# A change to a kernel

A Trainium2 kernel in Tile. Each change is traced through the code before it is run; then its result is given, and at the end why.

## The inputs

From the reference program:

~~~python
D_MODEL = 1024
BATCH = 1
SEQ = 512
DEPTH = 2
GRID_W = 64
CTX_LEN = 256
HEAD_DIM = 64
GROUP_WIDTH = D_MODEL // 4
D_MIX = 4 * GROUP_WIDTH
BLOCK = 128
WINDOW = 128
A_HEADS = GROUP_WIDTH // HEAD_DIM
A_KV = A_HEADS // 2
B_HEADS = GROUP_WIDTH // HEAD_DIM
B_KV = B_HEADS // 2
C_HEADS = GROUP_WIDTH // HEAD_DIM
C_DK = HEAD_DIM
C_DV = HEAD_DIM
C_CHUNK = 128
M_HEADS = GROUP_WIDTH // HEAD_DIM
M_HEADDIM = HEAD_DIM
M_GROUPS = 2
M_DSTATE = 128
M_CONV = 3
M_CHUNK = 128
M_WIDTH = M_HEADS * M_HEADDIM
CONV_CH = M_WIDTH + 2 * M_GROUPS * M_DSTATE
D_FF = 4 * D_MODEL
ROPE_BASE = 10000.0
EPS = 1e-6
SPLIT_SIZES = (
    A_HEADS * HEAD_DIM, A_KV * HEAD_DIM, A_KV * HEAD_DIM,
    B_HEADS * HEAD_DIM, B_KV * HEAD_DIM, B_KV * HEAD_DIM,
    C_HEADS * C_DK, C_HEADS * C_DK, C_HEADS * C_DV, C_HEADS * C_DV,
    4 * C_HEADS,
    M_WIDTH, M_WIDTH, M_GROUPS * M_DSTATE, M_GROUPS * M_DSTATE,
    2 * M_HEADS,
)
N_IN = int(sum(SPLIT_SIZES))
~~~

The reference program's inputs, by name, type and shape:

~~~text
x: float32 [1, 512, 1024]
c: float32 [1, 1024]
ctx: float32 [1, 256, 1024]
c_ctx: float32 [1024]
w_ada: float32 [2, 1024, 6144]
b_ada: float32 [2, 6144]
g_norm1: float32 [2, 1024]
g_norm2: float32 [2, 1024]
w_in: float32 [2, 1024, 3096]
sink_a: float32 [2, 4]
g_q_b: float32 [2, 64]
g_k_b: float32 [2, 64]
b_igate: float32 [2, 2, 4]
b_fgate: float32 [2, 2, 4]
g_mlstm: float32 [2, 256]
conv_w: float32 [2, 3, 768]
conv_b: float32 [2, 768]
a_log: float32 [2, 2, 4]
dt_bias: float32 [2, 2, 4]
d_skip: float32 [2, 4]
g_ssm: float32 [2, 256]
w_out: float32 [2, 1024, 1024]
w_ff1: float32 [2, 1024, 4096]
w_ff2: float32 [2, 4096, 1024]
g_final: float32 [1024]
~~~

## The kernel

This version passes the check below. Parts that the changes do not touch are left out, as marked.

~~~python
from contextlib import ExitStack
import concourse.bass as bass
import concourse.tile as tile
from concourse import mybir
from concourse._compat import with_exitstack
F32 = mybir.dt.float32
F32R = mybir.dt.float32r
I32 = mybir.dt.int32
BF16 = mybir.dt.bfloat16
AF = mybir.ActivationFunctionType
ALU = mybir.AluOpType
AX = mybir.AxisListType
PSUM = bass.MemoryType.PSUM
DRAM = bass.MemoryType.DRAM
P = 128
NL = 512
NX = 256
NT = NX + NL
NJ = NT // P
DEPTH = 2
EPS = 1e-6
BIG = 1e30
C_BADA, C_G1, C_G2, C_CW, C_CB, C_GM, C_GS, C_GB, C_GF = 0, 48, 56, 64, 82, 88, 90, 92, 94
NPC = 102
R_SINK, R_GATE, R_ALOG, R_DSK = 0, 4, 28, 36
NPR = 40
K_ID, K_LE, K_GE, K_HI, K_CV = 0, 128, 256, 384, 386
# ... lines 28 to 35 stand in the diff
    nc = tc.nc
    V, S, G, TE, SY = nc.vector, nc.scalar, nc.gpsimd, nc.tensor, nc.sync
    sb = ctx.enter_context(tc.tile_pool(name="sb", bufs=1))
    ps = ctx.enter_context(tc.tile_pool(name="ps", bufs=1, space=PSUM))
    dr = ctx.enter_context(tc.tile_pool(name="dr", bufs=1, space=DRAM))
    cnt = [0]
    def T(shape, dt=F32, tag=None, bufs=1, name=None):
        cnt[0] += 1
        nm = f"{name or tag}_{cnt[0]}"
        return sb.tile(list(shape), dt, tag=tag or nm, bufs=bufs, name=nm)
    slots = [0]
    def k6(role, shape, dt=F32, name="k6"):
        return T(shape, dt, f"k6_{slots[0][role]}", 1, name)
    def k3(shape, dt=F32R, name="k3"):
        return T(shape, dt, "k3", 16, name)
    def k4(shape, dt=F32, name="k4"):
        return T(shape, dt, "k4", 4, name)
    def ta(shape, dt=F32, name="ta"):
        return T(shape, dt, "ta", 5, name)
    def tf(shape, dt=F32, name="tf"):
        return T(shape, dt, "tf", 3, name)
    def th_(shape, dt=F32, name="th"):
        return T(shape, dt, "th", 4, name)
    def sm(shape, tag, dt=F32, bufs=1):
        return T(shape, dt, "s_" + tag, bufs, tag)
    def pt(shape, tag, bufs):
        cnt[0] += 1
        return ps.tile(list(shape), F32, tag=tag, bufs=bufs, name=f"{tag}_{cnt[0]}")
    def bulk(shape=(P, 512)):
        return pt(shape, "bulk", 2)
    def mx(shape=(P, 512)):
# ... lines 67 to 74 stand in the diff
            kw["bias"] = bias
        if accum is not None:
            kw["accum_out"] = accum
        return S.activation(o, i, f, scale=scale, **kw)
    def tt(o, a, b, op):
        return V.tensor_tensor(o, a, b, op)
    def ts(o, a, s1, s2_, op0, op1=None):
        if op1 is None:
            return V.tensor_scalar(o, a, s1, None, op0)
# ... lines 84 to 92 stand in the diff
    def bc(ap, shape, axis=-1):
        return ap.unsqueeze(len(ap.shape) if axis == -1 else axis).to_broadcast(list(shape))
    cs = T((P, NCST), name="cst")
    cc = sm((P, 8, 2), "cc")
# ... lines 97 to 105 stand in the diff
    mkn = T((P, P), BF16, name="mkn")
    pcs, prs, mods = [], [], []
    for l in range(DEPTH):
        pcs.append(T((P, NPC), name="pcol"))
        prs.append(T((P, NPR), name="prow"))
        mods.append(T((P, 2, 48), name="mod"))
# ... lines 112 to 115 left out
    act(sth, cc, AF.Tanh, scale=0.5)
    ts(sil, cc, 0.5, None, ALU.mult)
    stt(sil, sth, 1.0, sil, ALU.add, ALU.mult)
    silr = sm((P, 8, 4), "silr", F32R)
    V.tensor_copy(silr[:, :, 0:2], sil)
    tt(silr[:, :, 2:4], sil, silr[:, :, 0:2].bitcast(F32), ALU.subtract)
    sil2 = sm((P, 8, 4), "sil2")
    V.memset(sil2, 0.0)
    V.tensor_copy(sil2[:, :, 0:2], sil)
    V.tensor_copy(idb, ident)
# ... lines 126 to 142 stand in the diff
        v = sm((P, 24), "rv", bufs=2)[:, 0:n]
        y = sm((P, 24), "ry", bufs=2)[:, 0:n]
        w = sm((P, 24), "rw", bufs=2)[:, 0:n]
        ts(v, src, scale, eps, ALU.mult, ALU.add)
        ts(y.bitcast(I32), v.bitcast(I32), -0.5, float(0x5F3759DF), ALU.mult, ALU.add)
        for it in range(3):
            tt(w, y, y, ALU.mult)
            stt(w, w, -0.5, v, ALU.mult, ALU.mult)
# ... lines 151 to 157 stand in the diff
    raw_roles = [0, 1, 2, 4, 5, 6, 7, 8]
    def ada_first(i, cb):
        pt_ = s2()
        o, oc = pt_[0:4, 0, 0:256], pt_[:, 1, 0:4].rearrange("p (m v) -> p m v", v=2)
# ... lines 162 to 168 stand in the diff
            else:
                raw = k6(raw_roles[(2 * i + kh) % 8], (P, 4, 256), name="adaw")
                SY.dma_start(raw, wada[0, cb, kh])
                raws = [raw]
                rk = [raw[:, k, :] for k in range(4)]
            if mode == "D":
# ... lines 175 to 191 stand in the diff
            mm(oc[:, m, :], row[:, m * P:(m + 1) * P], cs[0:4, K_CV:K_CV + 2])
        tt(mods[0][:, :, 2 * cb:2 * cb + 2], oc.rearrange("p m v -> p v m"),
           pcs[0][:, C_BADA + 2 * cb:C_BADA + 2 * cb + 2].unsqueeze(1).to_broadcast([P, 2, 2]), ALU.add)
    ada_jobs = [(0, cb, (0, 1)) for cb in range(8, 24)]
    ada_jobs += [(1, cb, (0, 1) if cb < 8 else (0,)) for cb in range(24)]
    ada_state = {"i": 0, "pend": []}
    def ada_finish(keep=0):
        while len(ada_state["pend"]) > keep:
            l, cb, vs, accs = ada_state["pend"].pop(0)
# ... lines 201 to 207 stand in the diff
        i = ada_state["i"]
        ada_finish(keep)
        if i >= len(ada_jobs):
            return
        l, cb, vs = ada_jobs[i]
        with ExitStack() as st:
# ... lines 214 to 228 stand in the diff
                        if k > 0:
                            G.tensor_tensor(accs[vi], accs[vi], dst, ALU.add)
        ada_state["pend"].append((l, cb, vs, accs))
        ada_state["i"] = i + 1
    def feat(W, m, acts, sl):
        o = bulk((P, sl.stop - sl.start))
        ms = slice(m * P, (m + 1) * P)
        n = len(W)
        for k in range(n):
            h, lo = W[k]
            ah, al = acts[k]
            mm(o, h[:, ms], ah[:, sl], k == 0, False)
            mm(o, h[:, ms], al[:, sl], False, False)
            mm(o, lo[:, ms], ah[:, sl], False, k == n - 1)
        return o
    def tok_group(W, j, acts, n):
        o = bulk((P, n))
        js = slice(j * P, (j + 1) * P)
        for k in range(8):
            h, lo = W[k]
            ah, al = acts[k]
            mm(o, ah[:, js], h, k == 0, False)
            mm(o, ah[:, js], lo, False, False)
            mm(o, al[:, js], h, False, k == 7)
        return o
# ... lines 254 to 278 stand in the diff
        return s
    def norm_chunk(xv, sl, s, sh, row, h, lo, pool=False):
        t = ta((P, sl.stop - sl.start), name="xn")
        stt(t, xv, s, row, ALU.mult, ALU.mult)
        if pool:
            act(t, t, AF.Identity, bias=sh)
            act(h[:, sl], t, AF.Copy)
            G.tensor_tensor(lo[:, sl], t, h[:, sl].bitcast(F32), ALU.subtract)
            return
        act(h[:, sl], t, AF.Identity, bias=sh)
        stt(lo[:, sl], t, sh, h[:, sl].bitcast(F32), ALU.add, ALU.subtract)
    class Stream:
        def __init__(self):
            self.gen, self.credit, self.total = None, 0.0, 0.0
        def start(self, granules, total):
            assert self.gen is None
            self.gen, self.credit, self.total = self._run(granules), 0.0, total
        def _run(self, granules):
            nxt = granules[0][0]()
            for i, (_, groups) in enumerate(granules):
                W, nxt = nxt, None
                for gi, g in enumerate(groups):
                    if gi == PREF and i + 1 < len(granules):
                        nxt = granules[i + 1][0]()
                    yield from g(W)
                if nxt is None and i + 1 < len(granules):
# ... lines 305 to 310 stand in the diff
                except StopIteration:
                    self.gen = None
            if self.gen is None:
                self.credit = 0.0
        def flush(self):
            self.fill(1e9)
    stream = Stream()
    fill = stream.fill
    def g_feat(m, acts, sl, evac):
        def run(W):
            n = sl.stop - sl.start
            o = bulk((P, n))
            ms = slice(m * P, (m + 1) * P)
# ... lines 324 to 349 left out
    def g_do(f, t=0.05):
        def run(W):
            f()
            yield t
        return run
    xspill = dr.tile([P, 8, NL], F32, name="xspill")
    for l in range(DEPTH):
        slots[0] = MAPS[l]
        need = l < DEPTH - 1
        pc_, pr_, md = pcs[l], prs[l], mods[l]
# ... lines 360 to 378 stand in the diff
                s = norm_scale(l, v, C_G1, 8)
                for c in range(8):
                    norm_chunk(xr[c // 2][:, c % 2, sl], sl, s[:, c:c + 1], md[:, v, c:c + 1], row, *hs[c], pool=True)
# ... lines 382 to 390 stand in the diff
        def rotate(pp, g, a, rp):
            qs = tf((P, NL), name="qs")
            for b in range(4):
# ... lines 394 to 403 left out
        def put_q(src, eo, sl):
            E, O = eo[:, 0, sl], eo[:, 1, sl]
# ... lines 406 to 425 left out
        def attend_s(a, kv, j):
# ... lines 427 to 490 left out
            R = th_((P, P), name="R")
            V.tensor_copy(R.rearrange("p (e v) -> p e v", e=2), bc(den, (P, 2, 64)))
            return a, kv, j, blocks, Ps, R
        def attend_v(st, yt, mid, f):
# ... lines 495 to 524 left out
            tm = th_((P, P), name="tm")
            act(tm[0:64], pv[64:128, 0:P], AF.Copy)
            act(tm[64:128], pv[0:64, P:256], AF.Copy)
# ... lines 528 to 534 stand in the diff
            cur = [attend_s(a, *units[0])]
            fill(first)
            for i, (kv, j) in enumerate(units):
                st = cur[0]
                def mid():
                    if i + 1 < len(units):
# ... lines 541 to 546 stand in the diff
        VS = {a: k6(r, (P, 2, NJ, P), F32R, name="VS") for a, r in (("A", 4), ("B", 5))}
        for j in first_tok:
            o = tok_group(W, j, hs, 256)
# ... lines 550 to 553 left out
        W = granule(G_ABK, 0)
        khl["A"] = [k6(r, (P, 2, NT), F32R, name="KHL") for r in (6, 7)]
        pl = feat(W, 0, hs, LAT)
        put_k(rotate(pl, None, tf((P, NL), name="ra"), rp), khl["A"], LAT)
        put_k(feat(W, 0, hs, CTX), khl["A"], CTX)
        W = granule(G_AQ)
# ... lines 560 to 579 left out
        def gates():
# ... lines 581 to 599 left out
            ts(X[:, :, 0:8], u[:, :, 0:8], -1.0, None, ALU.mult)
            stt(X[:, :, 8:16], u[:, :, 8:16], -1.0, an.unsqueeze(1).to_broadcast([P, NJ, 8]), ALU.mult, ALU.mult)
            yield
# ... lines 603 to 609 stand in the diff
            tt(aS, GT[:, :, 0:8], cum[:, :, 0:8], ALU.subtract)
            R = th_((P, P), name="R")
            G.memset(R, 0.0)
            for d in range(2):
                V.tensor_copy(R[:, d * 32:d * 32 + 24].rearrange("p (j h) -> p j h", h=4), aS[:, :, d::2])
                V.tensor_copy(R[:, 64 + d * 32:88 + d * 32].rearrange("p (j h) -> p j h", h=4), cum[:, :, 8 + d::2])
            yield
            rt = bulk((P, P))
# ... lines 618 to 625 stand in the diff
            mm(me_ps[:, 24:48], RS[:, 0:1].to_broadcast([P, P]), cs[:, K_ID + 32:K_ID + 56])
            ME = sm((P, NJ, 8), "ME")
            for d in range(2):
# ... lines 629 to 672 left out
        t_lat, t_ctx, t_tok = 5.12, 2.56, 2.56
# ... lines 674 to 678 left out
            def run(o):
                if zs_[0] is None:
                    zs_[0] = k6(1, (P, NJ, 256), name="zs")
                tt(GT[:, j, :], o[:, 0:24], pr_[:, R_GATE:R_GATE + 24], ALU.add)
                if j in out_tok:
                    th = tf((P, 256), name="thz")
                    act(th, o[:, 24:280], AF.Tanh, scale=0.5)
                    stt(zs_[0][:, j, :], th, 1.0, o[:, 24:280], ALU.add, ALU.mult)
            return run
        def ev_conv(i, m, sl):
            def run(pp):
# ... lines 690 to 694 left out
                stt(uu[:, 1:n], pp[:, 0:n - 1], cwh[:, c:c + 1], uu[:, 1:n], ALU.mult, ALU.add)
                stt(uu[:, 0:n - 1], pp[:, 1:n], cwh[:, 12 + c:13 + c], uu[:, 0:n - 1], ALU.mult, ALU.add)
                th = tf((P, n), name="thd")
# ... lines 698 to 704 stand in the diff
            for m in range(2):
                for sl in ([LAT, CTX] if need or i < 2 else [LAT]):
                    gs.append(g_feat(m, hs, sl, ev_conv(i, m, sl)))
# ... lines 708 to 716 stand in the diff
        stream.flush()
        for _ in gsteps:
            pass
# ... lines 720 to 722 left out
        def ev_v(j):
            def run(o):
                if "v1" not in kv_t:
                    kv_t["v1"] = k6(0, (P, NJ, 4, 65), name="v1")
                    G.memset(kv_t["v1"][:, :, :, 64:65], 1.0)
                act(kv_t["v1"][:, j, :, 0:64], o.rearrange("p (h v) -> p h v", v=64), AF.Copy)
            return run
        def ev_c(name, role, m, sl, scale):
            def run(o):
                if name not in kv_t:
                    kv_t[name] = k6(role, (P, 2, NT), name=name)
                act(kv_t[name][:, m, sl], o, AF.Copy, scale=scale)
            return run
        grs = [(lambda: granule(G_CV), [g_tok(j, hs, 256, ev_v(j)) for j in first_tok] + [astep]),
               (lambda: granule(G_CK), [g_feat(m, hs, sl, ev_c("kT", 2, m, sl, 1.0)) for m in range(2) for sl in (LAT, CTX)] + [astep]),
# ... lines 738 to 743 stand in the diff
        for j in range(NJ):
            for src, dst, e in ((fX, xtok, 0), (fB, btok, 1)):
                xp = mx((P, 256))
# ... lines 747 to 756 left out
        for st in range(5):
# ... lines 758 to 780 left out
        raws = [d_raw(out_tok[0])]
# ... lines 782 to 821 left out
        yD = k6(4, (P, 2, NT), name="yD")
        for j in out_tok:
            js = slice(j * P, (j + 1) * P)
            ts(zs[:, j, :], zs[:, j, :], ssD[:, j:j + 1], None, ALU.mult)
            yp = mx((P, 256))
            for m in range(2):
# ... lines 828 to 835 stand in the diff
        kB = k6(1, (P, NT), name="kB")
        qB = k6(7, (P, 2, NT), name="qB")
        rp = load_rope()
        def ev_o(j):
            return lambda o: act(tho[:, j, :], o, AF.Tanh, scale=0.5)
        def norm_b(dst, sl, g, sqs):
            def run(pp):
                sq = tf((P, sl.stop - sl.start), name="bsq")
                act(sq, pp, AF.Square)
                if sl is LAT:
                    rotate(pp, g, dst, rp)
                else:
                    act(dst, pp, AF.Copy, scale=g)
                sqs.append(sq)
            return run
        def rms_b(sl, sqs, use):
            def run():
                sq = sqs.pop()
                nj = (sl.stop - sl.start) // P
                kc = bulk((P, nj, 2))
                for i in range(nj):
                    mm(kc[:, i, :], sq[:, i * P:(i + 1) * P], cs[:, K_HI:K_HI + 2])
                kr = sm((P, 8), "kr", bufs=2)[:, 0:2 * nj]
                rsq(kr, kc.rearrange("p j h -> p (j h)"), 1.0 / 64.0, EPS)
                use(kr, nj)
            return run
        def use_k(sl):
            def run(kr, nj):
                R = tf((P, nj, P), name="kR")
                V.tensor_copy(R.rearrange("p j (h v) -> p (j h) v", v=64), bc(kr, (P, 2 * nj, 64)))
                kRs.append(R)
            return run
        def apply_k(sl):
            def run():
                R = kRs.pop()
                n = sl.stop - sl.start
                kw = bulk((P, n))
                for i in range(n // P):
                    TE.transpose(kw[:, i * P:(i + 1) * P], R[:, i, :], ident)
                tt(kB[:, sl], kB[:, sl], kw, ALU.mult)
            return run
        def use_q(m, sl):
            def run(kr, nj):
                j0 = sl.start // P
                ts(rq[:, j0:j0 + nj, 2 * m:2 * m + 2], kr.rearrange("p (j h) -> p j h", h=2), 0.125, None, ALU.mult)
            return run
        kRs, sqk, sqq = [], [], []
        grs = [(lambda: granule(G_CO), [g_tok(j, hs, 256, ev_o(j)) for j in out_tok] + [astep])]
# ... lines 884 to 891 left out
        for sl in (CTX, LAT):
            gs.append(g_do(rms_b(sl, sqk, use_k(sl)), 0.5))
            gs.append(g_do(apply_k(sl), 0.5))
# ... lines 895 to 900 stand in the diff
            kp = mx((P, 256))
            for m in range(2):
                TE.transpose(kp[:, m * P:(m + 1) * P], kT[:, m, j * P:(j + 1) * P], ident)
# ... lines 904 to 908 left out
        for st in range(5):
# ... lines 910 to 934 left out
        for ji, j in enumerate(out_tok):
# ... lines 936 to 952 left out
            fill(2 * fC_)
            num = s2()
            for e in range(2):
# ... lines 956 to 983 stand in the diff
            yn = tho[:, j, :].rearrange("p (h v) -> p h v", v=64)
            G.tensor_tensor(yn, yn, bc(ssC[:, 4 * j:4 * j + 4], (P, 4, 64)), ALU.mult)
            yp = mx((P, 256))
            for m in range(2):
# ... lines 988 to 996 stand in the diff
            put_k(kB[:, sl], khl["B"], sl)
        for m in range(2):
# ... lines 999 to 1093 stand in the diff
        def ffn2(b, at):
            sls = segs_out if need else (HALVES if b == 7 else [LAT])
            def part(W, cb, sl):
                for m in range(2):
                    n = sl.stop - sl.start
                    pp = bulk() if n == NL or b == 7 else mx((P, n))
                    pp = pp[:, 0:n]
                    ms = slice(m * P, (m + 1) * P)
                    for k in range(4):
                        h, lo = W[k]
# ... lines 1104 to 1130 left out
    for sl in HALVES:
        row = rms_row(lambda c: xr[c // 2][:, c % 2, sl], 256)
# ... lines 1133 to 1138 left out
def _arrange(inputs):
# ... lines 1140 to 1142 left out
    def feat(t):
        return t.T.reshape(8, 128, -1).transpose(1, 0, 2)
    r["xin"] = np.concatenate([feat(a["ctx"][0]), feat(a["x"][0])], axis=2)
    r["cin"] = np.stack([a["c"][0].reshape(8, 128).T, a["c_ctx"].reshape(8, 128).T], axis=2)
    def blocks(w, n):
        d, k, m = w.shape
        return w.reshape(d, k // 512, 4, 128, m // n, n).transpose(0, 4, 1, 3, 2, 5)
# ... lines 1150 to 1152 left out
        for part in range(2):
# ... lines 1154 to 1158 left out
    def run(start, n):
        return np.arange(start, start + n)
# ... lines 1161 to 1163 left out
    eqf = np.concatenate([run(64 * h, 64) for h in eq])
    gates = [2048 + (2 * d + p) * 4 + h for p in range(2) for h in eq for d in range(2)] + hd(3088)
    w = a["w_in"]
    c0 = np.concatenate([np.array(gates), run(2320, 256)])
    r["win0"] = w[:, :, c0].reshape(-1, 8, 128, 280).transpose(0, 2, 1, 3)
    order = [run(1024, 256), run(1280, 256), 1792 + eqf, run(2064, 256), run(2576, 256), run(2832, 256),
# ... lines 1170 to 1176 stand in the diff
    def cols(v):
        return v.reshape(-1, 128).T
    pc, pr = [], []
    for l in range(depth):
# ... lines 1181 to 1204 left out
def kernel(**inputs):
# ... lines 1206 to 1210 left out
    arrays, args = {}, []
    for name in _INS:
        v = laid[name]
        arrays[f"in_{name}_dram"] = v
# ... lines 1215 to 1221 stand in the diff
    return _np.ascontiguousarray(got.transpose(2, 1, 0)).reshape(1, 512, 1024)
~~~

## The check

Each version is built for the chip and then run in the instruction-level simulator with its race detector on. The run must end, and the outputs must be finite and agree with the reference within bounds. A version can fail by a data race, a semaphore race, a deadlock, NaN or inf, wrong values, a read of memory that it has not written, or a refusal by the build. The simulator fills memory that was never written with NaN and refuses most reads of bytes that still belong to an earlier tile. Tile gives a tile its slot at its first write; tiles of one tag take their slots in the order in which the code first writes them, while other ready work may be reordered; a deadlock over slots is found when the kernel is built. The race detector takes semaphore waits and drains, with what follows from them, as order. Queue order serves between TensorE's matmuls and transposes, except in the row-tile case below; on another engine it does not order a compute instruction's write after an earlier compute instruction's read, whatever the distance. It also counts as data races, when nothing orders them, two engines on one PSUM bank and 32-partition quadrant, reads included; two matmuls from different row tiles of one tiling mode into one bank and quadrant; and two Pool instructions in which different Q7 cores both read or both write the same 16 partitions, the cores being counted from each operand's start partition. A wait on an engine's compute instruction covers its earlier compute instructions. Most reads of SBUF or PSUM bytes last written under another tensor's name are refused, padding included.

## Change 1, to the kernel above

~~~diff
--- before.py
+++ after.py
@@ -28,8 +28,24 @@
 NCST = 388
 G_CQ, G_CK, G_CO, G_DX, G_DB, G_DC, G_CV, G_AQ, G_ABK, G_BQ, G_ABV = range(11)
 ADA_FIRST = "PD"
-MAN = 0
 PREF = 1
+FC = (3.0, 1.5, 3.0, 4.0)
+ADAN = 16
+ADAACT = (range(8), ())
+NACC = 4
+NADAP = 2
+NWH = 6
+NWR = 4
+ADAW = 1
+NADAR = 2
+LAGS = (None, None, None, None)
+WIN0 = "V"
+WIN1 = "V"
+WA0 = "V"
+WF0 = "V"
+WF1 = "V"
+XPOS = 0
+NPOOL = 2
 ORDERS = ([0, 1, 2, 3, 4, 5], [1, 0, 5, 4, 3, 2])
 @with_exitstack
 def tile_hybrid_backbone(ctx, tc, xin, cin, wada, win0, win, wout, wf1, wf2, pcol, prow, cst, rope, out, dbg=None, stop=None):
@@ -67,8 +83,11 @@
         return pt(shape, "mx", 2)
     def s2():
         return pt((P, 2, 512), "s2", 2)
+    last_mm, marks, lag = [None], [], [None]
     def mm(o, l, r, start=True, stop=True):
-        return TE.matmul(o, lhsT=l, rhs=r, start=start, stop=stop)
+        i = TE.matmul(o, lhsT=l, rhs=r, start=start, stop=stop)
+        last_mm[0] = i.ins
+        return i
     def act(o, i, f, bias=None, scale=1.0, accum=None):
         kw = {}
         if bias is not None:
@@ -84,9 +103,6 @@
         return V.tensor_scalar(o, a, s1, s2_, op0, op1)
     def stt(o, a, s, b, op0, op1):
         return V.scalar_tensor_tensor(o, a, s, b, op0, op1)
-    def dump(name, ap):
-        if dbg is not None and name in dbg:
-            SY.dma_start(dbg[name], ap)
     def mark(name):
         if dbg is not None and hasattr(dbg, "mark"):
             dbg.mark(name)
@@ -97,9 +113,9 @@
     SY.dma_start(cc, cin)
     SY.dma_start(cs, cst)
     ident = cs[:, K_ID:K_ID + P]
-    ones = T((P, P), name="ones")
+    ones = T((P, 1), name="ones")
     G.memset(ones, 1.0)
-    zer = T((P, P), name="zer")
+    zer = T((P, 1), name="zer")
     G.memset(zer, 0.0)
     idb = T((P, P), BF16, name="idb")
     mkp = T((P, P), BF16, name="mkp")
@@ -126,17 +142,24 @@
     ts(mkp, cs[:, K_LE:K_LE + P], BIG, -BIG, ALU.mult, ALU.add)
     ts(mkn, cs[:, K_GE:K_GE + P], BIG, -BIG, ALU.mult, ALU.add)
     last_dma = [None]
+    wphase, WMODE = ["in"], {}
     def wload(srcs):
         res = []
-        for src in srcs:
+        for si, src in enumerate(srcs):
             _, nk, n = src.shape
-            raw = T((P, nk, n), F32, "wraw", 2)
-            last_dma[0] = SY.dma_start(raw, src).ins
-            h = T((P, nk, n), F32R, "wh", 3)
-            lo = T((P, nk, n), F32R, "wl", 3)
-            act(h, raw, AF.Copy)
-            tt(lo, raw, h.bitcast(F32), ALU.subtract)
-            res += [(h[:, k, :], lo[:, k, :]) for k in range(nk)]
+            mode = WMODE[wphase[0]]
+            mode = mode[si % len(mode)]
+            step = 2 if n <= 256 else 1
+            for k in range(0, nk, 2):
+                h = T((P, 2, n), F32R, "wh", NWH)
+                lo = T((P, 2, n), F32R, "wl", NWH)
+                for q in range(0, 2, step):
+                    raw = T((P, step, n), F32, "wraw", NWR)
+                    last_dma[0] = SY.dma_start(raw, src[:, k + q:k + q + step, :]).ins
+                    hv, lv = h[:, q:q + step], lo[:, q:q + step]
+                    act(hv, raw, AF.Copy)
+                    (V if mode == "V" else G).tensor_tensor(lv, raw, hv.bitcast(F32), ALU.subtract)
+                res += [(h[:, q, :], lo[:, q, :]) for q in range(2)]
         return res
     def rsq(out_, src, scale, eps):
         n = src.shape[1]
@@ -151,7 +174,7 @@
             stt(out_ if it == 2 else y, w, 1.5, y, ALU.add, ALU.mult)
     LAT = slice(NX, NT)
     CTX = slice(0, NX)
-    MAPS = (tuple(range(12)), (2, 6, 10, 3, 8, 7, 1, 5, 9, 4, 0, 11))
+    MAPS = (tuple(range(12)), (7, 1, 5, 3, 9, 2, 6, 10, 8, 4, 0, 11))
     XIN_ROLES, XOUT_ROLES = (3, 9, 10, 11), (3, 4, 0, 11)
     slots[0] = MAPS[0]
     xr = [k6(r, (P, 2, NT), name="x") for r in XIN_ROLES]
@@ -162,7 +185,7 @@
         for kh in range(2):
             mode = ADA_FIRST[(2 * i + kh) % len(ADA_FIRST)]
             if i == 7:
-                raws = [T((P, 2, 256), F32, "adar", 2) for _ in range(2)]
+                raws = [T((P, 2, 256), F32, "wraw", NWR) for _ in range(2)]
                 for q in range(2):
                     SY.dma_start(raws[q], wada[0, cb, kh][:, 2 * q:2 * q + 2, :])
                 rk = [raws[k // 2][:, k % 2, :] for k in range(4)]
@@ -175,17 +198,16 @@
                 for k in range(4):
                     mm(o, sil2[:, 4 * kh + k, :], rk[k], kh == 0 and k == 0, kh == 1 and k == 3)
                 continue
-            h = T((P, 4, 256), F32R, "wh", 3)
-            lo = T((P, 4, 256), F32R, "wl", 3)
             E_ = G if mode == "P" else V
-            for q, raw in enumerate(raws):
-                w = 4 // len(raws)
-                qs_ = slice(q * w, q * w + w)
-                act(h[:, qs_], raw, AF.Copy)
-                E_.tensor_tensor(lo[:, qs_], raw, h[:, qs_].bitcast(F32), ALU.subtract)
-            for k in range(4):
-                mm(o, silr[:, 4 * kh + k, :], h[:, k, :], kh == 0 and k == 0, False)
-                mm(o, silr[:, 4 * kh + k, :], lo[:, k, :], False, kh == 1 and k == 3)
+            for k in range(0, 4, 2):
+                h = T((P, 2, 256), F32R, "wh", NWH)
+                lo = T((P, 2, 256), F32R, "wl", NWH)
+                w = raws[k // 2] if i == 7 else raws[0][:, k:k + 2]
+                act(h, w, AF.Copy)
+                E_.tensor_tensor(lo, w, h.bitcast(F32), ALU.subtract)
+                for q in range(2):
+                    mm(o, silr[:, 4 * kh + k + q, :], h[:, q, :], kh == 0 and k + q == 0, False)
+                    mm(o, silr[:, 4 * kh + k + q, :], lo[:, q, :], False, kh == 1 and k + q == 3)
         row = tf((4, 256), name="adarow")
         act(row, o, AF.Copy)
         for m in range(2):
@@ -201,7 +223,7 @@
             ap_ = bulk((P, 2, 2))
             for vi, v in enumerate(vs):
                 for m in range(2):
-                    mm(ap_[:, vi, m:m + 1], accs[vi][:, m * P:(m + 1) * P], ones[:, 0:1])
+                    mm(ap_[:, vi, m:m + 1], accs[vi][:, m * P:(m + 1) * P], ones)
             for vi, v in enumerate(vs):
                 tt(mods[l][:, v, 2 * cb:2 * cb + 2], ap_[:, vi, :], pcs[l][:, C_BADA + 2 * cb:C_BADA + 2 * cb + 2], ALU.add)
     def ada_step(keep=1, gate=None):
@@ -214,15 +236,15 @@
             st.enter_context(tc.high_priority(offset=-1000000))
             if gate is not None:
                 st.enter_context(tc.issue_after(gate))
-            accs = [sm((P, 256), "acc", bufs=4) for _ in vs]
-            for k2 in range(4):
-                w = T((P, 2, 256), F32, "adar", 2)
-                SY.dma_start(w, wada[l, cb, k2 // 2][:, (k2 % 2) * 2:(k2 % 2) * 2 + 2, :])
+            accs = [sm((P, 256), "acc", bufs=NACC) for _ in vs]
+            for k2 in range(8 // ADAW):
+                w = T((P, ADAW, 256), F32, "adar", NADAR)
+                SY.dma_start(w, wada[l, cb, k2 * ADAW // 4][:, (k2 * ADAW) % 4:(k2 * ADAW) % 4 + ADAW, :])
                 for vi, v in enumerate(vs):
-                    for kk in range(2):
-                        k = 2 * k2 + kk
-                        dst = accs[vi] if k == 0 else T((P, 256), F32, "adap", 2)
-                        if l == 0:
+                    for kk in range(ADAW):
+                        k = ADAW * k2 + kk
+                        dst = accs[vi] if k == 0 else T((P, 256), F32, "adap", NADAP)
+                        if k % 8 in ADAACT[l]:
                             act(dst, w[:, kk, :], AF.Copy, scale=sil[:, k, v:v + 1])
                         else:
                             G.tensor_tensor(dst, w[:, kk, :], sil[:, k, v:v + 1].to_broadcast([P, 256]), ALU.mult)
@@ -254,25 +276,32 @@
     def split_act(src, h, lo, sl):
         act(h[:, sl], src, AF.Copy)
         tt(lo[:, sl], src, h[:, sl].bitcast(F32), ALU.subtract)
+    class Rms:
+        def __init__(self, n, E=None):
+            self.n, self.E, self.acc = n, E or V, None
+        def add(self, x):
+            q = tf((P, self.n), name="sq")
+            act(q, x, AF.Square)
+            if self.acc is None:
+                self.acc = q
+            else:
+                self.E.tensor_tensor(self.acc, self.acc, q, ALU.add)
+        def row(self):
+            nj = self.n // P
+            col = mx((P, nj))
+            for i in range(nj):
+                mm(col[:, i:i + 1], self.acc[:, i * P:(i + 1) * P], ones)
+            r = sm((P, 4), "rc", bufs=2)
+            rsq(r[:, 0:nj], col, 1.0 / 1024.0, EPS)
+            row = mx((P, self.n))
+            for i in range(nj):
+                mm(row[:, i * P:(i + 1) * P], r[:, i:i + 1].to_broadcast([P, P]), ident)
+            return row
     def rms_row(xv, n):
-        nj = n // P
-        acc = tf((P, n), name="ssq")
+        st = Rms(n)
         for c in range(8):
-            if c == 0:
-                act(acc, xv(c), AF.Square)
-            else:
-                q = tf((P, n), name="sq")
-                act(q, xv(c), AF.Square)
-                tt(acc, acc, q, ALU.add)
-        col = mx((P, nj))
-        for i in range(nj):
-            mm(col[:, i:i + 1], acc[:, i * P:(i + 1) * P], ones[:, 0:1])
-        r = sm((P, 4), "rc", bufs=2)
-        rsq(r[:, 0:nj], col, 1.0 / 1024.0, EPS)
-        row = mx((P, n))
-        for i in range(nj):
-            mm(row[:, i * P:(i + 1) * P], r[:, i:i + 1].to_broadcast([P, P]), ident)
-        return row
+            st.add(xv(c))
+        return st.row()
     def norm_scale(l, v, g0, sc0, cs_=slice(0, 8)):
         s = sm((P, 8), "sc", bufs=4)
         stt(s[:, cs_], mods[l][:, v, sc0 + cs_.start:sc0 + cs_.stop], 1.0, pcs[l][:, g0 + cs_.start:g0 + cs_.stop], ALU.add, ALU.mult)
@@ -305,6 +334,17 @@
                     nxt = granules[i + 1][0]()
         def fill(self, t):
             self.credit += t
+            self.total -= t
+            if lag[0] is None or t > 1e8:
+                return self._emit()
+            marks.append(last_mm[0])
+            if len(marks) <= lag[0]:
+                return self._emit()
+            keep = last_mm[0]
+            with tc.issue_after(marks[-1 - lag[0]]):
+                self._emit()
+            last_mm[0] = keep
+        def _emit(self):
             while self.credit > 0 and self.gen is not None:
                 try:
                     self.credit -= next(self.gen)
@@ -360,19 +400,32 @@
         first_tok = [2, 3, 4, 5, 0, 1]
         out_tok = first_tok if need else list(range(2, 6))
         segs_out = [LAT, CTX] if need else [LAT]
+        WMODE = {"in": (WIN0, WIN1)[l], "a": (WA0, WIN1)[l], "f": (WF0, WF1)[l]}
+        wphase[0] = "in"
         mark(f"L{l}norm1")
         hs = [(k3((P, NT), name="h"), k3((P, NT), name="hl")) for _ in range(8)]
         if l == 0:
+            def start_x():
+                for q in range(4):
+                    SY.dma_start(xr[q], xin[:, 2 * q:2 * q + 2, :])
+                for sl in (LAT, CTX):
+                    row = rms_row(lambda c: xr[c // 2][:, c % 2, sl], sl.stop - sl.start)
+                    for c in range(8):
+                        xv = xr[c // 2][:, c % 2, sl]
+                        tt(xv, xv, row, ALU.mult)
             for q in range(4):
-                SY.dma_start(xr[q], xin[:, 2 * q:2 * q + 2, :])
-            rows = {v: rms_row(lambda c, sl=sl: xr[c // 2][:, c % 2, sl], sl.stop - sl.start) for sl, v in ((LAT, 0), (CTX, 1))}
-            for q in range(4):
-                ada_first(2 * q, 4 + q)
-                ada_first(2 * q + 1, q)
+                for i in range(2):
+                    if 2 * q + i == XPOS:
+                        start_x()
+                    ada_first(2 * q + i, (4 + q, q)[i])
                 for sl, v in ((LAT, 0), (CTX, 1)):
                     s = norm_scale(l, v, C_G1, 8, slice(2 * q, 2 * q + 2))
                     for c in (2 * q, 2 * q + 1):
-                        norm_chunk(xr[c // 2][:, c % 2, sl], sl, s[:, c:c + 1], md[:, v, c:c + 1], rows[v], *hs[c])
+                        xv, hv = xr[c // 2][:, c % 2, sl], hs[c][0][:, sl]
+                        sc, sh = s[:, c:c + 1], md[:, v, c:c + 1]
+                        act(hv, xv, AF.Identity, bias=sh, scale=sc)
+                        ts(xv, xv, sc, sh, ALU.mult, ALU.add)
+                        (G if (c + v) % 2 == NPOOL else V).tensor_tensor(hs[c][1][:, sl], xv, hv.bitcast(F32), ALU.subtract)
         else:
             for sl, v in ((LAT, 0), (CTX, 1)):
                 row = rms_row(lambda c: xr[c // 2][:, c % 2, sl], sl.stop - sl.start)
@@ -382,9 +435,6 @@
             for q in range(4):
                 SY.dma_start(xspill[:, 2 * q:2 * q + 2, :], xr[q][:, :, LAT])
         xr = None
-        for c in range(8):
-            if l == 0:
-                dump(f"h{c}", hs[c][0].bitcast(F32))
         def granule(g, m=None):
             ms = slice(0, 256) if m is None else slice(m * P, (m + 1) * P)
             return wload([win[l, g, kh][:, :, ms] for kh in range(2)])
@@ -528,7 +578,7 @@
             tt(tm[0:64], pv[0:64, 0:P], tm[0:64], ALU.add)
             tt(tm[64:128], pv[64:128, P:256], tm[64:128], ALU.add)
             tt(yt[:, js], pv[:, 256:384], tm, ALU.mult)
-        def attention(a, y, first, last):
+        def attention(a, y, first, last, done=None):
             units = [(kv, j) for kv in range(2) for j in out_tok]
             nf = sum(2 if j < 2 else (4 if a == "B" else 3) for _, j in units) + len(units)
             f = (stream.total - first - last) / nf
@@ -541,6 +591,8 @@
                         cur[0] = attend_s(a, *units[i + 1])
                 attend_v(st, y[:, kv, :], mid, f)
                 fill(f)
+                if done is not None:
+                    done(kv, j)
         mark(f"L{l}inA")
         rp = load_rope()
         W = granule(G_ABV)
@@ -603,7 +655,7 @@
             cp = bulk((P, 192))
             mm(cp[:, 0:48], cs[:, K_LE:K_LE + P], X[:, :, 0::2])
             mm(cp[:, 48:96], cs[:, K_GE:K_GE + P], X[:, :, 1::2])
-            mm(cp[:, 96:192], ones, X)
+            mm(cp[:, 96:192], ones.to_broadcast([P, P]), X)
             for d in range(2):
                 V.tensor_copy(cum[:, :, d::2], cp[:, d * 48:(d + 1) * 48].rearrange("p (j c) -> p j c", j=NJ))
             V.tensor_copy(tot, cp[:, 96:192].rearrange("p (j c) -> p j c", j=NJ))
@@ -618,8 +670,8 @@
             TE.transpose(rt, R, ident)
             RS = th_((P, P), name="RS")
             V.tensor_copy(RS, rt)
-            V.tensor_tensor_scan(RS[0:24, :], zer[0:24, 0:P], rt[0:24, :], -BIG, op0=ALU.add, op1=ALU.max)
-            V.tensor_tensor_scan(RS[32:56, ::-1], zer[32:56, 0:P], rt[32:56, ::-1], -BIG, op0=ALU.add, op1=ALU.max)
+            V.tensor_tensor_scan(RS[0:24, :], zer[0:24].to_broadcast([24, P]), rt[0:24, :], -BIG, op0=ALU.add, op1=ALU.max)
+            V.tensor_tensor_scan(RS[32:56, ::-1], zer[32:56].to_broadcast([24, P]), rt[32:56, ::-1], -BIG, op0=ALU.add, op1=ALU.max)
             yield
             me_ps = bulk((P, 48))
             mm(me_ps[:, 0:24], RS[:, 127:128].to_broadcast([P, P]), cs[:, K_ID:K_ID + 24])
@@ -698,7 +750,7 @@
                 act(th, uu, AF.Tanh)
                 stt(uu, th, 1.0, uu, ALU.add, ALU.mult)
             return run
-        grs = [(lambda: wload([win0[l][:, 0:3], win0[l][:, 3:6], win0[l][:, 6:8]]),
+        grs = [(lambda: wload([win0[l]]),
                 [g_tok(j, hs, 280, ev_z(j)) for j in first_tok] + [gstep, astep])]
         for i, g in enumerate((G_DX, G_DB, G_DC)):
             gs = []
@@ -708,9 +760,8 @@
                 gs.append(gstep)
             grs.append((lambda g=g: granule(g), gs + [astep]))
         stream.start(grs, 6 * 2.8 + 4 * (t_lat + t_ctx) + 2 * (t_lat + (t_ctx if need else 0)))
-        man = ExitStack()
-        if MAN:
-            man.enter_context(tc.manual_schedule(engines={mybir.EngineType.PE}))
+        wphase[0] = "a"
+        lag[0] = LAGS[0]
         mark(f"L{l}attnA")
         yA = k6(3, (P, 2, NT), name="yA")
         attention("A", yA, 6.0, 8.0)
@@ -738,6 +789,7 @@
                (lambda: granule(G_CQ), [g_feat(m, hs, sl, ev_c("qT", 6, m, sl, 0.125)) for m in range(2) for sl in segs_out] + [astep])]
         stream.start(grs, 6 * t_tok + 2 * (t_lat + t_ctx) + 2 * (t_lat + (t_ctx if need else 0)))
         fD_ = stream.total / (12 * 0.5 + 5 * 1.5 + nout * 3.0 + 4)
+        lag[0] = LAGS[1]
         mark(f"L{l}Dstate")
         xtok = k6(11, (P, NJ, 256), name="xtok")
         btok = k6(6, (P, NJ, 256), name="btok")
@@ -828,8 +880,6 @@
                 TE.transpose(yp[:, m * P:(m + 1) * P], zs[:, j, m * P:(m + 1) * P], ident)
             for m in range(2):
                 act(yD[:, m, js], yp[:, m * P:(m + 1) * P], AF.Copy, scale=pc_[:, C_GS + m:C_GS + m + 1])
-        if l == 0:
-            dump("yD", yD)
         stream.flush()
         kT, qT, v1 = kv_t["kT"], kv_t["qT"], kv_t["v1"]
         tho = k6(11, (P, NJ, 256), name="tho")
@@ -895,6 +945,7 @@
         grs.append((lambda: granule(G_ABK, 1), gs + [astep]))
         stream.start(grs, nout * t_tok + 2 * (t_lat + (t_ctx if need else 0)) + t_lat + t_ctx + 4)
         fC_ = stream.total / (6 * 0.5 + 5 * 1.5 + nout * 3.0 + 4)
+        lag[0] = LAGS[2]
         mark(f"L{l}Cstate")
         ktok = k6(9, (P, NJ, 256), name="ktok")
         for j in range(NJ):
@@ -956,28 +1007,64 @@
                 for q in range(2):
                     for d in range(2):
                         mm(num[:, e, q * 130 + d * 65:q * 130 + d * 65 + 65], MB[:, d, 2 * e + q, :], v1[:, j, 2 * e + q, :])
-            y = k4((P, 2, 4, 65), name="yc")
             iv = inter[:, :, 0:260].rearrange("p e (c v) -> p e c v", v=65)
             nv = num[:, :, 0:260].rearrange("p e (c v) -> p e c v", v=65)
             dpv = E4[:, 2, j].rearrange("p (e c) -> p e c", e=2)
-            tt(y, iv, bc(dpv, (P, 2, 4, 65)), ALU.mult)
-            tt(y, y, nv, ALU.add)
-            y8 = y.rearrange("p e c v -> p (e c) v")
             den = sm((P, 8), "den", bufs=2)
-            stt(den, y8[:, :, 64], -1.0, y8[:, :, 64], ALU.mult, ALU.max)
+            de = den.rearrange("p (e c) -> p e c", e=2)
+            tt(de, iv[:, :, :, 64], dpv, ALU.mult)
+            tt(de, de, nv[:, :, :, 64], ALU.add)
+            stt(den, den, -1.0, den, ALU.mult, ALU.max)
             tt(den, den, E4[:, 3, j], ALU.max)
             V.reciprocal(den, den)
-            tt(y8[:, :, 0:64], y8[:, :, 0:64], bc(den, (P, 8, 64)), ALU.mult)
+            y8 = ta((P, 8, 64), name="yc")
+            y = y8.rearrange("p (e c) v -> p e c v", e=2)
+            tt(y, iv[:, :, :, 0:64], bc(dpv, (P, 2, 4, 64)), ALU.mult)
+            tt(y, y, nv[:, :, :, 0:64], ALU.add)
+            tt(y8, y8, bc(den, (P, 8, 64)), ALU.mult)
             yh = y8.rearrange("p (h d) v -> p h d v", d=2)
             ys_ = ta((P, 4, 64), name="ys")
-            G.tensor_tensor(ys_, yh[:, :, 0, 0:64], yh[:, :, 1, 0:64], ALU.add)
+            G.tensor_tensor(ys_, yh[:, :, 0], yh[:, :, 1], ALU.add)
             sq = ta((P, 4, 64), name="sqc")
             act(sq, ys_, AF.Square)
             V.tensor_reduce(ssC[:, 4 * j:4 * j + 4], sq, AX.X, ALU.add)
             stt(tho[:, j, :], tho[:, j, :], 1.0, ys_.rearrange("p h v -> p (h v)"), ALU.add, ALU.mult)
+        stream.flush()
+        asl = slice(0 if need else NX, NT)
+        HALVES = [slice(NX, NX + 256), slice(NX + 256, NT)]
+        ys = [None] * 8
+        def split_y(i, src):
+            hh, ll = k3((P, NT), name="yh"), k3((P, NT), name="yl")
+            split_act(src[:, asl], hh, ll, asl)
+            ys[i] = (hh, ll)
+        xr = []
+        def load_x():
+            q = len(xr)
+            xr.append(k6(XOUT_ROLES[q], (P, 2, NT), name="x"))
+            if l == 0:
+                SY.dma_start(xr[q], xin[:, 2 * q:2 * q + 2, :])
+            else:
+                SY.dma_start(xr[q][:, :, LAT], xspill[:, 2 * q:2 * q + 2, :])
+        def add_res(pp, sl, c, gi):
+            xv = xr[c // 2][:, c % 2, sl]
+            stt(xv, pp, md[:, 0 if sl.start >= NX else 1, gi + c:gi + c + 1], xv, ALU.mult, ALU.add)
+        def ev_res(sl, c, gi):
+            return lambda o: add_res(o, sl, c, gi)
+        for i, yy in ((0, yA), (6, yD)):
+            for m in range(2):
+                split_y(i + m, yy[:, m, :])
+            load_x()
+        load_x()
+        grs = []
+        for idx, part in (((0, 1, 6, 7), 0), ((4, 5), 1)):
+            for cb in range(4):
+                grs.append((lambda cb=cb, part=part: wload([wout[l, cb, part][:, 0:len(((0, 1, 6, 7), (4, 5))[part])]]),
+                            [(lambda W, m=m, sl=sl, cb=cb, idx=idx: g_feat(m, [ys[i] for i in idx], sl, ev_res(sl, 2 * cb + m, 16))(W))
+                             for m in range(2) for sl in segs_out]))
+        stream.start(grs, 6 * (t_lat + (t_ctx if need else 0)))
         t4 = slice(4 * tsl.start, 4 * NJ)
         rsq(ssC[:, t4], ssC[:, t4], 1.0 / 64.0, EPS)
-        fill(4 * fC_)
+        fill(FC[0])
         yC = k6(8, (P, 2, NT), name="yC")
         for j in out_tok:
             js = slice(j * P, (j + 1) * P)
@@ -988,9 +1075,8 @@
                 TE.transpose(yp[:, m * P:(m + 1) * P], tho[:, j, m * P:(m + 1) * P], ident)
             for m in range(2):
                 act(yC[:, m, js], yp[:, m * P:(m + 1) * P], AF.Copy, scale=gmh[:, m:m + 1])
-        if l == 0:
-            dump("yC", yC)
-        stream.flush()
+            fill(FC[1])
+        load_x()
         mark(f"L{l}inB")
         khl["B"] = [k6(r, (P, 2, NT), F32R, name="KHL") for r in (9, 2)]
         for sl in (LAT, CTX):
@@ -999,95 +1085,111 @@
             eos["B", m] = k6((6, 10)[m], (P, 2, NT), F32R, name="EO")
             for sl in segs_out:
                 put_q(qB[:, m, sl], eos["B", m], sl)
-        asl = slice(0 if need else NX, NT)
-        ys = [None] * 8
-        def split_y(i, src):
-            hh, ll = k3((P, NT), name="yh"), k3((P, NT), name="yl")
-            split_act(src[:, asl], hh, ll, asl)
-            ys[i] = (hh, ll)
-        for i, yy in ((4, yC), (6, yD)):
-            for m in range(2):
-                split_y(i + m, yy[:, m, :])
-        xr = [k6(r, (P, 2, NT), name="x") for r in XOUT_ROLES[1:]]
-        for i, yy in ((0, yA),):
-            for m in range(2):
-                split_y(i + m, yy[:, m, :])
-        xr = [k6(XOUT_ROLES[0], (P, 2, NT), name="x")] + xr
-        for q in range(4):
-            if l == 0:
-                SY.dma_start(xr[q], xin[:, 2 * q:2 * q + 2, :])
-            else:
-                SY.dma_start(xr[q][:, :, LAT], xspill[:, 2 * q:2 * q + 2, :])
-        def add_res(pp, sl, c, gi):
-            xv = xr[c // 2][:, c % 2, sl]
-            stt(xv, pp, md[:, 0 if sl.start >= NX else 1, gi + c:gi + c + 1], xv, ALU.mult, ALU.add)
-        def ev_res(sl, c, gi):
-            return lambda o: add_res(o, sl, c, gi)
-        grs = [(lambda cb=cb: wload([wout[l, cb, 1]]),
-                [g_feat(m, ys[4:8], sl, ev_res(sl, 2 * cb + m, 16)) for m in range(2) for sl in segs_out]) for cb in range(4)]
-        stream.start(grs, 4 * (t_lat + (t_ctx if need else 0)))
+        for m in range(2):
+            split_y(4 + m, yC[:, m, :])
+        fill(FC[2])
+        lag[0] = LAGS[3]
         mark(f"L{l}attnB")
         yB = k6(8, (P, 2, NT), name="yB")
-        attention("B", yB, 5.0, 0.0)
+        yS = {}
+        def split_b(m, sl):
+            if m not in yS:
+                yS[m] = k6((7, 1)[m], (P, 2, NT), F32R, name="yS")
+            split_act(yB[:, m, sl], yS[m][:, 0, :], yS[m][:, 1, :], sl)
+        def done_b(kv, j):
+            if j == 5:
+                split_b(kv, LAT)
+            if j == 1:
+                split_b(kv, CTX)
+        attention("B", yB, FC[3], 0.0, done_b)
         stream.flush()
         ada_step()
-        man.close()
         mark(f"L{l}wout")
-        HALVES = [slice(NX, NX + 256), slice(NX + 256, NT)]
-        for m in range(2):
-            split_y(2 + m, yB[:, m, :])
-        late = []
+        NE = NX + 2
+        h2 = [(k3((P, NE + NL), name="h"), k3((P, NE + NL), name="hl")) for _ in range(8)]
+        fsegs = [(LAT, slice(NE, NE + NL), 0), (CTX, slice(0, NX), 1)] if need else [(HALVES[0], slice(0, 256), 0), (HALVES[1], slice(NE, NE + 256), 0)]
+        sc2 = [norm_scale(l, v, C_G2, 32) for v in range(2 if need else 1)]
+        for c in range(8):
+            sh = md[:, 0:2, 24 + c]
+            act(h2[c][0][:, NX:NE], sh, AF.Copy)
+            tt(h2[c][1][:, NX:NE], sh, h2[c][0][:, NX:NE].bitcast(F32), ALU.subtract)
+        ysb = [(yS[m][:, 0, :], yS[m][:, 1, :]) for m in range(2)]
+        rms, rowt, late = [Rms(sl.stop - sl.start, G) for sl, _, _ in fsegs], [], []
+        def x_chunk(i, c):
+            sl, d, v = fsegs[i]
+            xv, sc = xr[c // 2][:, c % 2, sl], sc2[v][:, c:c + 1]
+            h, lo = h2[c]
+            act(h[:, d], xv, AF.Copy, scale=sc)
+            stt(lo[:, d], xv, sc, h[:, d].bitcast(F32), ALU.mult, ALU.subtract)
+            rms[i].add(xv)
+        def out_part(W, cb, i):
+            for m in range(2):
+                add_res(feat(W, m, ysb, fsegs[i][0]), fsegs[i][0], 2 * cb + m, 16)
+                x_chunk(i, 2 * cb + m)
+        def put_row(i):
+            sl = fsegs[i][0]
+            row = rms[i].row()
+            if need or i == 0:
+                rowt.append(tf((P, sl.stop - sl.start if need else NL), name="row"))
+            act(rowt[-1] if need else rowt[0][:, i * 256:i * 256 + 256], row, AF.Copy)
         for cb in range(4):
-            W = wload([wout[l, cb, 0]])
-            sls = segs_out if need else HALVES
-            for i, sl in enumerate(sls):
-                if cb >= 1 and i == len(sls) - 1:
-                    late.append((W, cb, sl))
-                    continue
-                for m in range(2):
-                    add_res(feat(W, m, ys[0:4], sl), sl, 2 * cb + m, 16)
-        for W, cb, sl in late:
-            for m in range(2):
-                add_res(feat(W, m, ys[0:4], sl), sl, 2 * cb + m, 16)
+            W = wload([wout[l, cb, 1][:, 2:4]])
+            out_part(W, cb, 0)
+            if cb >= 1:
+                late.append((W, cb))
+            else:
+                out_part(W, cb, 1)
+        put_row(0)
+        for W, cb in late:
+            out_part(W, cb, 1)
+        put_row(1)
         if l == 0:
-            while ada_state["i"] < 16:
+            while ada_state["i"] < ADAN:
                 ada_step()
             ada_finish()
-            for q in range(4):
-                dump(f"x{q}", xr[q])
+        wphase[0] = "f"
         mark(f"L{l}ffn")
-        h2 = [(k3((P, NT), name="h"), k3((P, NT), name="hl")) for _ in range(8)]
-        for sl in segs_out if need else HALVES:
-            v = 0 if sl.start >= NX else 1
-            row = rms_row(lambda c: xr[c // 2][:, c % 2, sl], sl.stop - sl.start)
-            s = norm_scale(l, v, C_G2, 32)
-            for c in range(8):
-                norm_chunk(xr[c // 2][:, c % 2, sl], sl, s[:, c:c + 1], md[:, v, 24 + c:25 + c], row, *h2[c], pool=c % 2 == 1)
-        AT_ROLES = ((8, 7, 1, 5), (9, 2, 6, 10))
+        AT_ROLES = ((9, 2, 6, 10), (8, 7, 1, 5))
+        psegs = [(0, slice(NE, NE + NL)), (1, slice(0, NE))] if need else [(0, slice(0, NE)), (1, slice(NE, NE + 256))]
         def ffn1(b):
             rl = AT_ROLES[b % 2]
             at = [(k6(rl[2 * i], (P, 2, NT), F32R, name="ah"), k6(rl[2 * i + 1], (P, 2, NT), F32R, name="al")) for i in range(2)]
             for cb in range(2):
                 W = wload([wf1[l, 2 * b + cb, kh] for kh in range(2)])
-                if cb:
-                    ada_step()
-                for m in range(2):
-                    o = s2()
+                if cb or b < 16 - ADAN:
+                    ada_step(0 if b == 1 and cb else 1)
+                os_ = [s2(), s2()] if b == 0 else None
+                ks = [(m, [i], k) for i in range(2) for m in range(2) for k in range(8)] if b == 0 else [(m, [0, 1], k) for m in range(2) for k in range(8)]
+                for m, pi, k in ks:
+                    if b > 0 and k == 0:
+                        o = s2()
+                    elif b == 0:
+                        o = os_[m]
                     ms = slice(m * P, (m + 1) * P)
-                    parts = [(o[:, 0, :], LAT)] + ([(o[:, 1, 0:NX], CTX)] if need else [])
-                    if not need and b == 0:
-                        parts = [(o[:, i, 0:256], sl) for i, sl in enumerate(HALVES)]
-                    for k in range(8):
-                        h, lo = W[k]
-                        for pp, sl in parts:
-                            mm(pp, h[:, ms], h2[k][0][:, sl], k == 0, False)
-                            mm(pp, h[:, ms], h2[k][1][:, sl], False, False)
-                        for pp, sl in parts:
-                            mm(pp, lo[:, ms], h2[k][0][:, sl], False, k == 7)
+                    h, lo = W[k]
+                    parts = [(o[:, psegs[i][0], 0:psegs[i][1].stop - psegs[i][1].start], psegs[i][1]) for i in pi]
+                    for pp, sl in parts:
+                        mm(pp, h[:, ms], h2[k][0][:, sl], k == 0, False)
+                        mm(pp, h[:, ms], h2[k][1][:, sl], False, False)
+                    for pp, sl in parts:
+                        mm(pp, lo[:, ms], h2[k][0][:, sl], False, k == 7)
+                    if k < 7 or pi[-1] == 0:
+                        continue
                     r = k4((P, NT), name="relu")
+                    bs = sm((P, 2), "bs", bufs=4)
                     ah, al = at[cb][0][:, m, :], at[cb][1][:, m, :]
-                    for pp, sl in parts:
-                        act(r[:, sl], pp, AF.Relu)
+                    if need:
+                        V.tensor_copy(bs, o[:, 1, NX:NE])
+                        evs = [(o[:, 0, :], LAT, 0), (o[:, 1, 0:NX], CTX, 1)]
+                    else:
+                        V.tensor_copy(bs, o[:, 0, NX:NE])
+                        evs = [(o[:, :, 0:256], LAT, 0)]
+                    for pp, sl, v in evs:
+                        rv, rw = r[:, sl], rowt[v]
+                        if not need:
+                            rv, rw = rv.rearrange("p (i n) -> p i n", i=2), rw.rearrange("p (i n) -> p i n", i=2)
+                        tt(rv, pp, rw, ALU.mult)
+                        act(r[:, sl], r[:, sl], AF.Relu, bias=bs[:, v:v + 1])
                         tt(r[:, sl], r[:, sl], r[:, sl], ALU.mult)
                         split_act(r[:, sl], ah, al, sl)
             return [(at[f // 2][0][:, f % 2, :], at[f // 2][1][:, f % 2, :]) for f in range(4)]
@@ -1170,7 +1272,7 @@
              1536 + eqf, heads(0, 4), np.concatenate([heads(256, 2), heads(768, 2)]), heads(512, 4),
              np.concatenate([run(384, 128), run(896, 128)])]
     r["win"] = blocks(w[:, :, np.concatenate(order)], 256)
-    r["wout"] = blocks(a["w_out"][:, np.concatenate([run(0, 512), 512 + eqf, run(768, 256)])], 256)
+    r["wout"] = blocks(a["w_out"][:, np.concatenate([run(0, 256), run(768, 256), 512 + eqf, run(256, 256)])], 256)
     r["wf1"] = blocks(a["w_ff1"], 256)
     r["wf2"] = blocks(a["w_ff2"], 256).transpose(0, 2, 1, 3, 4, 5)
     depth = w.shape[0]
@@ -1215,7 +1317,7 @@
         args.append(nc.dram_tensor(f"in_{name}_dram", v.shape, mybir.dt.from_np(v.dtype), kind="ExternalInput").ap())
     for i, (shape, dtype) in enumerate(_OUTS):
         args.append(nc.dram_tensor(f"out_{i}_dram", shape, mybir.dt.from_np(_np.dtype(dtype)), kind="ExternalOutput").ap())
-    with tile.TileContext(nc, schedule_with_timeline_sim=True) as tc:
+    with tile.TileContext(nc, schedule_with_timeline_sim=False) as tc:
         tile_hybrid_backbone(tc, *args)
     r = _run(nc, [arrays], core_ids=[0])
     got = r.results[0]["out_0_dram"]
~~~

### Trace

1. Hunks in order.
- Constants: `NWH = 6`, `NWR = 4`, `ADAW = 1`, `NADAR = 2`, `XPOS = 0`, `NPOOL = 2`, `LAGS` all None.
- `mm` records `last_mm`; `dump` removed.
- `ones`, `zer` shrink to (P, 1).
- `wload`: tags `wh`/`wl` become (P, 2, n) with 6 slots; `wraw` 4 slots.
- `MAPS[1]` is a new k6 permutation.
- `ada_first`: `wraw` raws, paired `wh`/`wl`. `ada_step`: `adar` (P, 1, 256); layer 1 on Pool.
- `Rms` class: accumulator and squares on `tf` (3 slots), `col`/`row` on `mx` (2 banks).
- `fill` gains an unused lag path.
- Layer 0 norm1 normalises `xr` in place.
- `attention` gains `done`; `ones`/`zer` broadcast into a matmul and two scans.
- `win0` loaded as one source; manual schedule dropped.
- C output: `y8` on `ta`; wout stream, `split_y`, `load_x` moved earlier.
- `yS` on k6 roles 7, 1; `h2` widened to 770 columns; `Rms` on Pool; `rowt` on `tf`.
- `ffn1`: roles swapped, scaling after the matmul, `bs`.
- `wout` row order; timeline scheduling off.

2. `wload` slots. n = 256: step 2, one raw per pair. `win0`: n = 280, step 1, nk = 8, four pairs. A granule takes 4 of 6 `wh` slots. `PREF = 1` traces the next granule before group 1: two tiles fit, the third waits for the current granule's last group. Its `act(hv, raw, ...)` is traced ahead of ScalarE evacuations such as `ev_z`. Does ScalarE block the `bulk` release? The passing code had 3 slots and 2 tiles per `granule` call (3 for `win0`), so its second prefetched tile also waited on later groups, and Tile may reorder other ready work. Same-tag first-write order is fixed, and the current granule's `bulk` tiles do not wait on the prefetched `wh` tiles. No cycle here. The late list holds cb 0..3, one pair each: 4 of 6.

3. `mx` in `start_x`. LAT: `col`, `row` fill both banks; the eight `tt(xv, xv, row, ...)` free `row` before CTX needs its own. The overwritten x is reloaded by `load_x` from `xin` in layer 0 and from `xspill` in layer 1. `(c + v) % 2 == 2` never holds, so VectorE runs the subtract.

4. `tf` in the wout phase, layer 0. First writes: cb 0, i 0, c 0: acc0 (slot A); c 1: q (B). `out_part(W, 0, 1)`: acc1 (C), q reuses B once Pool has added it. Later squares cycle through B. `put_row(0)`: `rms[0].row()` reads acc0 by matmul; `rowt[0]` takes B or A. The late squares use the remaining slot, acc1 still live. `put_row(1)`: `rowt[1]` takes that slot. Peak 3 of 3. Both rows live through the FFN; `ffn1` and `ada_step` allocate no `tf`. The middle of `ffn2` is left out. Layer 1: one `rowt` of width 512, halves written by two `act` calls, leaving two slots for the final `rms_row` (acc plus q).

5. `k3`, 16 slots. `hs` holds all 16 until the C stream is flushed; `stream.flush()` precedes `split_y`. Then `ys` takes 8 + 4 = 12. `h2` needs 16: four are free, the others come after attention B's `stream.flush()`, whose groups never read `h2`. `yS` sits on k6, so nothing in `k3` survives. Size 770 × 4 = 3080 B against 3072 B; growth is small. `wh`, `wl` stay at about 13 KiB each; `wraw` and `adar` shrink.

6. k6 roles. `load_x` order: role 3 after `yA` is split, role 4 after `yD`, role 0 after `v1`'s last read in the C loop, role 11 after `tho`'s transposes. Is `xr[3]` needed too early? The stream yields cb 0 first; cb 3 touches c = 6, 7, so `xr[3]`. Before `load_x()` fill totals 3 + 6 × 1.5 = 12 (layer 0) or 3 + 4 × 1.5 = 9 (layer 1). The total `6 * (t_lat + t_ctx)` = 46.1 over 24 k-units gives 7.68 per part-0 granule; cb 3 starts at 23.0. Layer 1: 30.7 total, 5.12 per granule, cb 3 at 15.4. Both lie past the fill, assuming yields follow those figures; the `g_feat` yield is left out. Part 1 reads `ys[4]` lazily in `(lambda W, ...: g_feat(...)(W))`, starting at 30.7 or 20.5, and `split_y(4 + m)` comes before `fill(FC[2])`.

7. `yS`: role 7 after `put_q` consumes `qB`, role 1 after `put_k` consumes `kB`. `done_b`: order 2, 3, 4, 5, 0, 1, so j = 5 completes LAT and j = 1 completes CTX for `yB[:, kv]`. `AT_ROLES[0]` = 9, 2, 6, 10 are free after attention B; `AT_ROLES[1]` = 8, 7, 1, 5 after wout. Across layers: layer 0 output sits in slots 3, 4, 0, 11; `MAPS[1]` sends XIN roles 3, 9, 10, 11 to 3, 4, 0, 11, matching. Role 4 maps to slot 9, role 0 to 7; the map covers 0..11 once each.

8. `wout` rows. New order: 0–255 (A), 768–1023 (D), C, B. Part 0 = `ys` 0, 1, 6, 7; part 1 `[:, 0:2]` = C with `ys` 4, 5; `[:, 2:4]` = B with `ysb`. All eight chunks are added once.

9. FFN algebra. W·(x·s·r + sh) = r·W·(x·s) + W·sh. Columns 256:258 of `h2` hold the shift for v = 0, 1. Layer 0: CTX part reads 0:258, all written (0:256 by `x_chunk`), into bank 1; `bs = o[:, 1, 256:258]`. LAT reads 258:770 into bank 0. Layer 1 reads 0:258 and 258:514, both written. Does layer 1 read unwritten `md[:, 1, 24 + c]`? `ada_jobs` gives `(0,)` only for cb ≥ 8, and columns 24..31 are cb 12..15, so v = 1 is never written by the jobs. `sh = md[:, 0:2, 24 + c]` reads both v. Lines 112–115, after the `mods` allocation, are left out.

10. Following that read. `ada_finish` writes `mods[l][:, v, ...]` only for `v in vs`. `sc2` is limited by `range(2 if need else 1)`, and the old norm used v = 0 only in layer 1, so the passing code never read these bytes and had no reason to clear them. No printed line writes `mods[1][:, 1, 16:48]`. In layer 1, `act(h2[c][0][:, NX:NE], sh, AF.Copy)` therefore reads unwritten SBUF, which holds NaN. The `mod` tile has a unique tag, so no earlier tile owns the bytes. By data flow alone, the value would pass into `h2` column 257, the matmul output column 257 and `bs[:, 1]`. Matmul columns are independent, and `evs` in layer 1 uses v = 0 only, so the outputs stay finite. The check lists a read of unwritten memory as a failure.

11. Remaining places. The broadcast `ones` lhsT resembles `r[:, i:i + 1].to_broadcast`; it is fp32, with dim 0 untouched. Scan inputs: `zer` in SBUF, `rt` in PSUM, one PSUM tensor. `tt(de, iv, dpv)` and `tt(de, de, nv)` each take one PSUM input. In b = 0, `os_` holds both `s2` slots; groups lie in separate banks. Job timing for layer 1's `md` columns depends on left-out `astep` counts.

12. Weighing. Slots, roles and arithmetic close on printed lines. The one fault found is the layer 1 read of `md[:, 1, 24:32]`, met on every schedule unless a left-out line clears `mods`. It may surface as NaN entering a matmul or pass unflagged because the column is unused. A build refusal is possible but not shown. The forecast is a read of never-written memory.

Verdict before the run: it reads memory that it has not written, or goes out of bounds (chance of passing: 35 in 100).

### Result

The version read memory that it had not written, or went out of bounds.

~~~text
RuntimeError: Attempt to read data for sbuf tensor mod_13_81 (id: 18) accessed memory that's partially uninitialized
~~~

## Trying a fix

Step 10 found this fault. `mod_13_81` is layer 1's `mod` tile, the thirteenth allocation counted by `cnt`; "partially uninitialized" fits written v = 0 beside unwritten v = 1 in `sh`. A repair must keep both `h2` shift columns written while reading only v = 0.

~~~diff
--- before.py
+++ after.py
@@ -1111,5 +1111,5 @@
         sc2 = [norm_scale(l, v, C_G2, 32) for v in range(2 if need else 1)]
         for c in range(8):
-            sh = md[:, 0:2, 24 + c]
+            sh = md[:, 0:2, 24 + c] if need else md[:, 0:1, 24 + c].to_broadcast([P, 2])
             act(h2[c][0][:, NX:NE], sh, AF.Copy)
             tt(h2[c][1][:, NX:NE], sh, h2[c][0][:, NX:NE].bitcast(F32), ALU.subtract)
~~~

Layer 1 now reads only the v = 0 shift and repeats it into columns 256 and 257, so the matmul over `slice(0, NE)` and the copy into `bs` read written bytes. Layer 0 is unchanged, and no tile or slot is added. The broadcast has the form already used on `sil`. The remaining risk is a later fault in the layer 1 FFN or its left-out lines, which this stop hid. Chance of passing: 82 in 100.

The patched version passed the check.

The run confirms that no unwritten `mod` byte is read any more and that nothing else fails the check; it was not run on a chip. The patch cures the fault and gives up nothing of the change. "must keep ... reading only v = 0" is too strong: clearing `mods[1][:, 1, 24:32]` before `sh` is read would also supply written bytes, at the cost of an extra write.

## Why change 1 failed

By the check's rule, an activation such as this one may not read unwritten SBUF bytes, used or not. Before the change, `md[:, v, 24 + c:25 + c]` was read per segment, and layer 1's `HALVES` give v = 0 only.

By the code, only the checker objects (not run on a chip): the stale value reaches `h2` column 257, output column 257 and `bs[:, 1]`, and layer 1's `evs` uses `bs[:, 0:1]` alone.

The trace in hindsight. Steps 9 and 10 decided it, from `ada_jobs` and `ada_finish`.

False steps:
- Step 2, "The late list holds cb 0..3 … 4 of 6": `if cb >= 1` keeps cb 1..3, three pairs.
- Step 5, "`wraw` and `adar` shrink": `wraw` stays at 8192 B (2 × 4096 before, 4 × 2048 after); only `adar` falls, 4096 B to 2048 B.
- Step 5, "`wh`, `wl` stay at about 13 KiB each": each grows from 12288 B (3 × 4096) to 13440 B (6 × 2240, set by `win0`'s n = 280).

The results settle step 12's doubts: no left-out line clears those `mods[1]` bytes, the read of `mods[1]` is flagged although its value ends in an unused column, and the build accepts the kernel. Step 6 rested on the left-out `g_feat` yield, step 4 on the left-out part of `ffn2`, step 11 on left-out `astep` counts; the patched version keeps those lines and passes.

To carry over. When a change widens a read over an index of a partly filled table (here both v of `md`), list what the writers cover in every layer and branch. Most reads of unwritten elements, such as this `act`'s, fail the check even if the value is discarded later.
